# Transformer block with adaptive modulation, attention, pooling mixer and gated FFN

A Trainium2 kernel in raw Bass for eight cores, and a series of changes to it. Each change is traced through the code, then its result is given.

Each core runs one transformer block over 2048 tokens. `Sched` collects a program per engine; `op` and `dma` turn `reads` and `writes` keys into semaphore waits, and `Buf.k` names arena bytes by 256-byte grains, so buffers that share bytes share keys. A five-stage pipeline over `items` projects, normalises, rotates and transposes q and k through PSUM banks 6 and 7. Then 288 attention steps (32 units of 9) run, with pool pieces in bank 6 and `wt_sum` blocks on the Vector engine fitted between them; `wt_sum` forms the remaining modulation vectors from `crow`. The last phase computes the output projection, gated FFN and final norm in two passes of 1024 tokens, with weights streamed through a ring of two buffers.

## The inputs

The reference program's inputs, by name, type and shape, before any split over the cores:

~~~text
x: float32 [8, 2048, 2048]
c: float32 [8, 2048]
ctx: float32 [8, 256, 2048]
c_ctx: float32 [2048]
w_ada: float32 [1, 2048, 12288]
b_ada: float32 [1, 12288]
norm_mix: float32 [1, 2048]
norm_ffn: float32 [1, 2048]
w_in: float32 [1, 2048, 2560]
pool_w: float32 [1, 4, 256, 256]
pool_scale: float32 [1, 1024]
q_norm: float32 [1, 128]
k_norm: float32 [1, 128]
w_out: float32 [1, 2048, 2048]
w_gate: float32 [1, 2048, 5632]
w_up: float32 [1, 2048, 5632]
w_down: float32 [1, 5632, 2048]
final_norm: float32 [2048]
~~~

## The kernel

This version passes the check below. Parts that the changes do not touch are left out, as marked.

~~~python
import contextlib
import math
import numpy as np
import concourse.bass as bass
import concourse.mybir as mybir
from concourse.bass_utils import run_bass_kernel_spmd
F32 = mybir.dt.float32
BF16 = mybir.dt.bfloat16
AF = mybir.ActivationFunctionType
ALU = mybir.AluOpType
AX = mybir.AxisListType
T = 2048
D = 2048
CTX = 256
DFF = 5632
NF = 44
EPS = 1e-6
POOL_WINDOWS = (2, 4, 8, 16)
ENGS = ("pe", "act", "dve", "pool", "sp")
GRAIN = 256
class Sched:
    def __init__(self):
        self.prog = {e: [] for e in ENGS}
        self.cnt = {}
        self.lastw = {}
        self.readers = {}
        self.seen = {e: {} for e in ENGS}
# ... lines 28 to 38 left out
        def add(k, v):
            if toks.get(k, 0) < v:
                toks[k] = v
# ... lines 42 to 56 left out
    def _emit_waits(self, eng, toks, skip_self):
        for k in sorted(toks):
            v = toks[k]
            if k == eng and skip_self:
                continue
            if self.seen[eng].get(k, 0) >= v:
                continue
            self.seen[eng][k] = v
            self.prog[eng].append(("wait", k, v))
# ... lines 66 to 74 left out
    def op(self, eng, fns, reads=(), writes=()):
        if callable(fns):
            fns = [fns]
        reads, writes = self._flat(reads), self._flat(writes)
        toks = self._collect(eng, reads, writes)
        self._emit_waits(eng, toks, skip_self=(eng == "pe"))
        self.cnt[eng] = self.cnt.get(eng, 0) + 1
        tok = (eng, self.cnt[eng])
        self.prog[eng].append(("op", fns, eng, 1))
        self._record(tok, reads, writes)
        return tok
    def dma(self, queue, out, in_, group, reads=(), writes=(), slow=False):
        reads, writes = self._flat(reads), self._flat(writes)
        toks = self._collect(queue, reads, writes)
        if self.cnt.get(group, 0) > 0:
            toks[group] = self.cnt[group]
        self._emit_waits(queue, toks, skip_self=False)
        self.cnt[group] = self.cnt.get(group, 0) + 16
        tok = (group, self.cnt[group])
        self.prog[queue].append(("op", [lambda e, o=out, i=in_: e.dma_start(out=o, in_=i, allow_slow_non_contiguous=True) if slow else e.dma_start(out=o, in_=i)], group, 16))
        self._record(tok, reads, writes)
        return tok
    def final_wait(self, eng, groups):
        toks = {g: self.cnt[g] for g in groups if self.cnt.get(g, 0) > 0}
        self._emit_waits(eng, toks, skip_self=False)
    def generate(self, nc):
        keys = [k for k, v in self.cnt.items() if v > 0]
        with contextlib.ExitStack() as st:
            sems = {k: st.enter_context(nc.semaphore("s_" + str(k))) for k in keys}
# ... lines 104 to 116 left out
            block.tensor(run("pe"))
            block.scalar(run("act"))
            block.vector(run("dve"))
            block.gpsimd(run("pool"))
            block.sync(run("sp"))
class Buf:
    def __init__(self, arena, width, off, shape, dt):
# ... lines 124 to 126 left out
        for d in shape[1:]:
            nb *= d
        assert off % 4 == 0 and nb % 4 == 0 and off + nb <= width * 4, (off, shape)
        self.nb = nb
        self.end = off + nb
        a = arena[:, off // 4:(off + nb) // 4]
        if dt != F32:
            a = a.bitcast(dt)
        if len(shape) == 3:
            a = a.rearrange("p (a b) -> p a b", a=shape[1])
        elif len(shape) == 4:
            a = a.rearrange("p (a b c) -> p a b c", a=shape[1], b=shape[2])
        self.ap = a
    def k(self, *sel):
        dims = self.shape[1:]
        sel = list(sel) + [None] * (len(dims) - len(sel))
        runs = [(0, 1)]
        for d, s in zip(dims, sel):
            lo, hi = (0, d) if s is None else ((s, s + 1) if isinstance(s, int) else s)
            if (lo, hi) == (0, d):
                runs = [(b * d, n * d) for b, n in runs]
            else:
                runs = [((b + i) * d + lo, hi - lo) for b, n in runs for i in range(n)]
        out = set()
        for b, n in runs:
            a0 = self.off + b * self.esz
            a1 = a0 + n * self.esz
            out.update(range(a0 // GRAIN, (a1 - 1) // GRAIN + 1))
        return sorted(out)
def build_program():
    nc = bass.Bass("TRN2", target_bir_lowering=False)
    def din(name, shape):
        return nc.dram_tensor(name, list(shape), F32, kind="ExternalInput").ap()
    x_d = din("x", [T, D])
    ctx_d = din("ctx", [CTX, D])
    cc_d = din("cc", [128, 2, 16])
    wada_d = din("wada", [8, 128, 16, 512])
    wadat_d = din("wadat", [64, 128, D])
    bcol_d = din("bcol", [128, 96])
    vecs_d = din("vecs", [128, 40])
    gqk_d = din("gqk", [2, 128])
    fn_d = din("fn", [D])
    win_d = din("win", [5, 128, 16, 512])
    pw_d = din("pw", [128, 4, 2, 256])
    wo_d = din("wo", [8, 128, 4096])
    wgu_d = din("wgu", [NF, 128, 4096])
    wd_d = din("wd", [16, 128, 11 * 512])
    cmat_d = din("cmat", [128, 21, 128])
    rope_d = din("rope", [128, 2, 16, 64])
    pfix_d = din("pfix", [128, 4, 2, 8])
    crow_d = nc.dram_tensor("crow", [128, 16], F32, kind="Internal").ap()
    grow_d = nc.dram_tensor("grow", [2, 128, 16], F32, kind="Internal").ap()
    out_d = nc.dram_tensor("out", [T, D], F32, kind="ExternalOutput").ap()
    s = Sched()
    with contextlib.ExitStack() as st:
        ARENA_W = 53200
        arena = st.enter_context(nc.sbuf_tensor("arena", [128, ARENA_W], F32))
        P = [st.enter_context(nc.psum_tensor("ps%d" % i, [128, 1024], F32)) for i in range(4)]
        def buf(off, shape, dt):
            return Buf(arena, ARENA_W, off, shape, dt)
        def bank(b):
            return P[b // 2][:, (b % 2) * 512:(b % 2) * 512 + 512]
        def bank_bf(b, n):
            return bank(b).bitcast(BF16)[:, 0:n * 128].rearrange("p (a b) -> p a b", a=n)
        def ps(b):
            return ("ps", b)
        O_QT, O_CP, O_GB, O_SM, O_OV = 0, 32768, 65536, 90112, 93696
        QT = buf(O_QT, [128, 8, T], BF16)
        CP = buf(O_CP, [128, 8, T], BF16)
        GB = buf(O_GB, [128, 3, D], F32)
        small = {"o": O_SM}
        def sm(shape, dt):
            b = buf(small["o"], shape, dt)
            small["o"] += b.nb
            assert small["o"] <= O_OV
            return b.ap
# ... lines 203 to 208 left out
        sc2 = sm([128, 16, 2], BF16)
        cc = sm([128, 2, 16], F32)
        stat = sm([128, 64], F32)
        pfix = sm([128, 4, 2, 8], F32)
# ... lines 213 to 217 left out
        def cat(j):
            return (CP, j) if j < 8 else (QT, j - 8)
        def cat_ap(j, c0, c1):
            b_, jj = cat(j)
            return b_.ap[:, jj, c0:c1]
        def cat_k(j, c0, c1):
            b_, jj = cat(j)
            return b_.k(jj, (c0, c1))
        HX = [buf(O_OV + g * 16384, [128, 16, 512], BF16) for g in range(4)]
        U = [buf(O_OV + 65536 + i * 16384, [128, 16, 512], BF16) for i in range(2)]
        kT = buf(O_OV + 98304, [128, 2, T + CTX], BF16)
        V = buf(O_OV + 107520, [128, 18, 2, 130], BF16)
        gS = buf(O_OV + 116992, [128, 2, 128], F32)
        assert V.end <= gS.off and gS.end <= ARENA_W * 4
        wring = [buf(O_CP + i * 16384, [128, 16, 512], BF16) for i in range(2)]
        xt = [buf(O_QT + i * 8192, [128, D], F32) for i in range(2)] + [buf(O_GB + 8192 + i * 8192, [128, D], F32) for i in range(2)]
# ... lines 234 to 245 left out
        wt = [buf(HX[0].off + i * 8192, [128, D], F32) for i in range(3)]
        crow = buf(HX[0].off + 24576, [128, D], F32)
        o = HX[2].off
        bands = buf(o, [128, 20, 128], BF16); o += 5120
        poolw = buf(o, [128, 4, 2, 256], BF16); o += 4096
        assert o <= HX[2].end
        o = HX[3].off
        pooled = [buf(o + i * 2048, [128, 2, 512], BF16) for i in range(2)]; o += 4096
        E = [buf(o + i * 2048, [128, 1024], BF16) for i in range(4)]; o += 8192
        osb = [buf(o + i * 1024, [128, 512], BF16) for i in range(2)]; o += 2048
        assert o <= HX[3].end
        x1 = buf(O_OV, [128, 8, D], F32)
        o = x1.end
        ring = [buf(o + i * 11264, [128, 5632], BF16) for i in range(2)]; o += 22528
        sg = [buf(o + i * 2048, [128, 512], F32) for i in range(2)]; o += 4096
        tmp3 = [buf(o + i * 2048, [128, 512], F32) for i in range(2)]; o += 4096
        actT = buf(o, [128, 11, 1024], BF16)
        xn3 = [buf(o + 4096 + i * 4096, [128, D], BF16) for i in range(4)]; o += 22528
        assert o <= ARENA_W * 4, o
        s.dma("sp", cc, cc_d, "g_cc", writes=["cc"])
        s.dma("sp", bcol, bcol_d, "g_sm0", writes=["bcol"])
        s.dma("sp", vecs, vecs_d, "g_sm1", writes=["vecs"])
        s.dma("pool", ident, cmat_d[:, 0, :], "g_id", writes=["ident"])
        s.op("act", lambda e: e.activation(out=sc2[:, :, 0], in_=cc[:, 0, :], func=AF.Silu), reads=["cc"], writes=["sc2a"])
        s.op("act", lambda e: e.activation(out=sc2[:, :, 1], in_=cc[:, 1, :], func=AF.Silu), reads=["cc"], writes=["sc2b"])
        s.op("act", lambda e: e.activation(out=cc[:, 0, :], in_=cc[:, 0, :], func=AF.Silu), reads=["cc"], writes=["cc"])
        def wada_mods(ch, slot, b):
            part = ch // 4
            base = part * 16 + (ch % 4) * 4
            modps = bank(b)[:, 0:128].rearrange("p (a b) -> p a b", b=2)
            def piece(blk):
                s.op("pe", [lambda e, kc=kc: e.matmul(modps[:, base + blk, :], lhsT=slot.ap[:, kc, blk * 128:(blk + 1) * 128], rhs=sc2[:, kc, :],
                                                      start=(kc == 0), stop=(kc == 15)) for kc in range(16)],
                     reads=[slot.k(), "sc2a", "sc2b"], writes=[ps(b)])
                if blk == 3:
                    s.op("dve", lambda e: e.tensor_tensor(out=modsb[:, base:base + 4, :], in0=modps[:, base:base + 4, :],
                                                          in1=bcol[:, base:base + 4].unsqueeze(2).to_broadcast([128, 4, 2]), op=ALU.add),
                         reads=[ps(b), "bcol"], writes=["mod%d" % part, ("mod", ch)])
            return [lambda blk=blk: piece(blk) for blk in range(4)]
        def win_load(n, sl, after=()):
            s.dma("pool", wring[sl].ap, win_d[n], "g_w%d" % sl, reads=after, writes=[wring[sl].k()])
        def wada_load(ch, dst, group, after=()):
            s.dma("pool", dst.ap, wada_d[ch], group, reads=after, writes=[dst.k()])
        def row_src(k):
            return x_d[k * 128:(k + 1) * 128, :] if k < 16 else ctx_d[(k - 16) * 128:(k - 15) * 128, :]
        def xt_of(k):
            return xt[k % 4] if k < 16 else xt[k - 14]
        def xn_of(k):
            return xn[k % 8] if k < 16 else xn[k - 10]
        def x_load(k, after=()):
            t_ = xt_of(k)
            s.dma("pool", t_.ap, row_src(k), "g_x%d" % xt.index(t_), reads=after, writes=[t_.k()])
        def x_rows(k):
            t_, n_ = xt_of(k), xn_of(k)
            sl = k % 4
            ss, rs = xst[:, sl:sl + 1], xst[:, 4 + sl:5 + sl]
            s.op("act", lambda e: e.activation(out=n_.ap, in_=t_.ap, func=AF.Square, accum_out=ss), reads=[t_.k()], writes=[n_.k(), ("ss", sl)])
            s.op("act", lambda e: e.activation(out=ss, in_=ss, func=AF.Sqrt, scale=1.0 / D, bias=EPS), reads=[("ss", sl)], writes=[("ss", sl)])
            s.op("dve", lambda e: e.reciprocal(out=rs, in_=ss), reads=[("ss", sl)], writes=[("rs", sl)])
            s.op("dve", lambda e: e.tensor_scalar(out=n_.ap, in0=t_.ap, scalar1=rs, scalar2=None, op0=ALU.mult), reads=[t_.k(), ("rs", sl)], writes=[n_.k(), ("row", k)])
        tcnt = {"i": 0}
        def x_turn(g, jp):
            nt = 4 if g < 4 else 2
            b = 4 + tcnt["i"] % 3
            W = nt * 128
# ... lines 311 to 324 left out
            else:
                s.op("act", lambda e: e.activation(out=dst, in_=src, func=AF.Copy), reads=[ps(b)], writes=[dk])
            tcnt["i"] += 1
        def scale_win(slot, kcs):
            for kc in kcs:
                s.op("dve", lambda e, kc=kc: e.tensor_scalar(out=slot.ap[:, kc, :], in0=slot.ap[:, kc, :], scalar1=ABv[:, 0, kc:kc + 1], scalar2=None, op0=ALU.mult),
                     reads=[slot.k(kc), ("AB0", kc // 4)], writes=[slot.k(kc)])
        def modulate(g):
            a = 0 if g < 4 else 1
            for j in range(16):
                h_ = HX[g] if g < 4 else hxc
                v, vk = h_.ap[:, j, :], h_.k(j)
                s.op("dve", lambda e, j=j, v=v: e.tensor_scalar(out=v, in0=v, scalar1=ABv[:, a, j:j + 1], scalar2=modsb[:, j, a:a + 1], op0=ALU.mult, op1=ALU.add),
                     reads=[vk, ("AB%d" % a, j // 4), ("mod", j // 4)], writes=[vk])
        def inproj(slot, t, b, kcs=range(16), ctx=False):
            src, t = (hxc, t) if ctx else (HX[t // 4], t % 4)
            s.op("pe", [lambda e, kc=kc: e.matmul(bank(b), lhsT=src.ap[:, kc, t * 128:(t + 1) * 128], rhs=slot.ap[:, kc, :], start=(kc == 0), stop=(kc == 15)) for kc in kcs],
                 reads=[slot.k((kcs[0], kcs[-1] + 1)), src.k((kcs[0], kcs[-1] + 1), (t * 128, (t + 1) * 128))], writes=[ps(b)])
        def u_out(n, t, b):
            u_ = U[n]
            if t % 2:
                s.op("dve", lambda e: e.tensor_copy(out=u_.ap[:, t, :], in_=bank(b)), reads=[ps(b)], writes=[u_.k(t)])
            else:
                s.op("act", lambda e: e.activation(out=u_.ap[:, t, :], in_=bank(b), func=AF.Copy), reads=[ps(b)], writes=[u_.k(t)])
        ascale = [wring[1], HX[2], HX[3], ashift[0]]
        for k in range(4):
            x_load(k)
        wada_load(4, ascale[0], "g_a0")
        s.dma("sp", gqk[:, 0, :], gqk_d[0].partition_broadcast(128), "g_sm0", writes=["gq"])
        s.dma("sp", gqk[:, 1, :], gqk_d[1].partition_broadcast(128), "g_sm1", writes=["gk"])
        s.dma("sp", pfix, pfix_d, "g_pfix", writes=["pfix"])
        s.dma("sp", crow_d, cc[:, 0, :], "g_cr", reads=["cc"], writes=["crow"])
        for k in range(4):
            x_rows(k)
            x_load(k + 4)
        win_load(0, 0)
        for c in range(1, 4):
            wada_load(4 + c, ascale[c], "g_a%d" % c)
        for jp in range(8):
            x_turn(0, jp)
        for k in range(4, 8):
            x_rows(k)
            x_load(k + 4)
        KT = 7
        for c in range(4):
            for piece in wada_mods(4 + c, ascale[c], 7):
                piece()
# ... lines 372 to 389 left out
        def shift_chunk(c):
            for piece in wada_mods(c, ashift[c % 2], 7):
                piece()
# ... lines 393 to 397 left out
        for t in range(KT, 16):
# ... lines 399 to 414 left out
            if t == 9:
                for k in (16, 17):
                    x_load(k)
                s.dma("pool", rope.ap, rope_d, "g_rope", writes=[rope.k()])
                wada_load(0, ashift[0], "g_a3")
            if t == 12:
# ... lines 421 to 457 left out
        def g_tables(n):
            kind, t, _ = items[n]
            a = 0 if kind == "q" else 1
            tb = tabs[n % 4]
            cv = rope.ap[:, 0, t, :].unsqueeze(2).to_broadcast([128, 64, 2])
# ... lines 463 to 469 left out
        def nh_of(n):
            return 4 if items[n][0] == "q" else 2
        def st_mm(n):
            kind, t, wn = items[n]
            inproj(wring[slots[wn]], t, (n + 4) % 6, ctx=(kind == "c"))
            if kind in "qk":
                g_tables(n)
        def st_square(n):
            kind, t, wn = items[n]
            b = (n + 4) % 6
            W = nh_of(n) * 128
            s.op("act", lambda e: e.activation(out=junk.ap[:, 0:W], in_=bank(b)[:, 0:W], func=AF.Square), reads=[ps(b)], writes=[junk.k((0, W))])
        def st_reduce(n):
            nh = nh_of(n)
            ss = sqs[n % 3][:, 0:nh]
            s.op("dve", lambda e: e.tensor_reduce(out=ss, in_=junk.ap[:, 0:nh * 128].rearrange("p (h d) -> p h d", h=nh), axis=AX.X, op=ALU.add),
                 reads=[junk.k((0, nh * 128))], writes=[("sqs", n % 3)])
            s.op("act", lambda e: e.activation(out=ss, in_=ss, func=AF.Sqrt, scale=1.0 / 128, bias=EPS), reads=[("sqs", n % 3)], writes=[("sqs", n % 3)])
        def st_scale(n):
            kind, t, wn = items[n]
            nh, b = nh_of(n), (n + 4) % 6
            ss, rq = sqs[n % 3][:, 0:nh], rqs[n % 3][:, 0:nh]
            if kind in "kc":
                kt = t if kind == "c" else 2 + t
                s.op("act", lambda e: e.activation(out=V.ap[:, kt, :, 0:128], in_=bank(b)[:, 256:512].rearrange("p (g d) -> p g d", g=2), func=AF.Copy),
                     reads=[ps(b)], writes=[V.k(kt)])
            s.op("dve", lambda e: e.reciprocal(out=rq, in_=ss), reads=[("sqs", n % 3)], writes=[("rqs", n % 3)])
            s.op("act", [lambda e, h=h: e.activation(out=qn[n % 2].ap[:, h * 128:(h + 1) * 128], in_=bank(b)[:, h * 128:(h + 1) * 128], func=AF.Copy, scale=rq[:, h:h + 1])
                         for h in range(nh)],
                 reads=[ps(b), ("rqs", n % 3)], writes=[qn[n % 2].k()])
        def st_rope(n, part):
            kind, t, wn = items[n]
            nh = nh_of(n)
            W = nh * 128
            q_, tb = qn[n % 2], tabs[n % 4]
            q3 = q_.ap[:, 0:W].rearrange("p (h d) -> p h d", h=nh)
            q4 = q_.ap[:, 0:W].rearrange("p (h i t) -> p h i t", h=nh, t=2)
            r_ = qr[n % 2]
            if kind == "c":
                if part == 0:
                    s.op("dve", lambda e: e.tensor_tensor(out=r_.ap[:, 0:W].rearrange("p (h d) -> p h d", h=nh), in0=q3, in1=gqk[:, 1, :].unsqueeze(1).to_broadcast([128, nh, 128]), op=ALU.mult),
                         reads=[q_.k(), "gk"], writes=[r_.k()])
                return
            if part == 0:
                s.op("dve", lambda e: e.tensor_tensor(out=t1.ap[:, 0:W].rearrange("p (h d) -> p h d", h=nh), in0=q3, in1=tb.ap[:, 0, :].unsqueeze(1).to_broadcast([128, nh, 128]), op=ALU.mult),
                     reads=[q_.k(), tb.k(0)], writes=[t1.k()])
            elif part == 1:
                s.op("dve", lambda e: e.tensor_tensor(out=t2.ap[:, 0:W].rearrange("p (h i t) -> p h i t", h=nh, t=2), in0=q4[:, :, :, ::-1],
                                                      in1=tb.ap[:, 1, :].rearrange("p (i t) -> p i t", t=2).unsqueeze(1).to_broadcast([128, nh, 64, 2]), op=ALU.mult),
                     reads=[q_.k(), tb.k(1)], writes=[t2.k()])
            else:
                s.op("dve", lambda e: e.tensor_tensor(out=r_.ap[:, 0:W], in0=t1.ap[:, 0:W], in1=t2.ap[:, 0:W], op=ALU.add),
                     reads=[t1.k(), t2.k()], writes=[r_.k()])
        def st_turn(n):
            b = 6 + n % 2
            pT = bank_bf(b, nh_of(n))
            s.op("pe", [lambda e, h=h: e.transpose(out=pT[:, h, :], in_=qr[n % 2].ap[:, h * 128:(h + 1) * 128], identity=ident) for h in range(nh_of(n))],
                 reads=[qr[n % 2].k(), "ident"], writes=[ps(b)])
        def st_out(n):
            kind, t, wn = items[n]
            b = 6 + n % 2
            if kind == "q":
                h0 = (wn - 2) * 4
                dst, dk = QT.ap[:, h0:h0 + 4, t * 128:(t + 1) * 128], QT.k((h0, h0 + 4), (t * 128, (t + 1) * 128))
            else:
                c = t * 128 if kind == "c" else CTX + t * 128
                dst, dk = kT.ap[:, :, c:c + 128], kT.k(None, (c, c + 128))
            pT = bank_bf(b, nh_of(n))
            s.op("act", lambda e: e.activation(out=dst, in_=pT, func=AF.Copy), reads=[ps(b)], writes=[dk])
        def wt_load(blk):
            if blk < 64:
                s.dma("sp", wt[blk % 3].ap, wadat_d[blk], "g_wt%d" % (blk % 3), writes=[wt[blk % 3].k()])
        def wt_sum(blk):
            w_ = wt[blk % 3]
            s.op("dve", lambda e: e.scalar_tensor_tensor(out=w_.ap, in0=w_.ap, scalar=1.0, in1=crow.ap, op0=ALU.mult, op1=ALU.mult, accum_out=modf[:, blk:blk + 1]),
                 reads=[w_.k(), crow.k()], writes=[w_.k(), ("mf", blk)])
            wt_load(blk + 3)
            if blk % 16 == 15:
                q = blk // 16
                mv = modf[:, 16 * q:16 * q + 16]
                s.op("dve", lambda e: e.tensor_tensor(out=mv, in0=mv, in1=bcol[:, 32 + 16 * q:48 + 16 * q], op=ALU.add),
                     reads=[("mf", i) for i in range(16 * q, 16 * q + 16)] + ["bcol"], writes=[("mfp", q)])
                if q in (0, 3):
                    gi = q // 3
                    s.dma("pool", grow_d[gi], mv, "g_gr", reads=[("mfp", q)], writes=[("grow", gi)])
                    s.dma("pool", GB.ap[:, 2, :], grow_d[gi].rearrange("p b -> (p b)").partition_broadcast(128), "g_gb", reads=[("grow", gi)], writes=[GB.k(2)])
                    s.op("pool", lambda e: e.tensor_copy(out=GB.ap[:, gi, :].rearrange("q (b p) -> q b p", b=16), in_=GB.ap[:, 2, :].rearrange("q (p b) -> q b p", b=16)),
                         reads=[GB.k(2)], writes=[GB.k(gi)])
        def pool_pieces(idx):
            g, i = idx // 4, idx % 4
            w = POOL_WINDOWS[g]
            pl = pooled[idx % 2]
            Ug = U[g // 2]
            def window(kc, b):
                c0 = (g % 2) * 256 + kc * 128
                fns, rk = [], []
                for tb in range(4):
                    tblk = 4 * i + tb
                    lst = [(tblk, 3 if tblk == 0 else (4 if tblk == 15 else 0))]
                    if tblk > 0:
                        lst.append((tblk - 1, 1))
                    if tblk < 15:
                        lst.append((tblk + 1, 2))
                    for li, (sb_, bt) in enumerate(lst):
                        rk += Ug.k(sb_, (c0, c0 + 128))
                        fns.append(lambda e, tb=tb, sb_=sb_, bt=bt, li=li, nl=len(lst):
                                   e.matmul(bank(b)[:, tb * 128:(tb + 1) * 128], lhsT=Ug.ap[:, sb_, c0:c0 + 128], rhs=bands.ap[:, g * 5 + bt, :], start=(li == 0), stop=(li == nl - 1)))
                s.op("pe", fns, reads=[rk, bands.k()], writes=[ps(b)])
                s.op("dve", lambda e: e.tensor_scalar(out=pl.ap[:, kc, :], in0=bank(b), scalar1=1.0 / w, scalar2=None, op0=ALU.mult), reads=[ps(b)], writes=[pl.k(kc)])
                if i in (0, 3):
                    lo, e_ = (0, 0) if i == 0 else (504, 1)
                    s.op("dve", lambda e: e.tensor_tensor(out=pl.ap[:, kc, lo:lo + 8], in0=bank(b)[:, lo:lo + 8], in1=pfix[:, g, e_, :], op=ALU.mult),
                         reads=[ps(b), "pfix"], writes=[pl.k(kc)])
            def mix(dc, b):
                c = g * 2 + dc
                s.op("pe", [lambda e, kc=kc: e.matmul(bank(b), lhsT=poolw.ap[:, g, kc, dc * 128:(dc + 1) * 128], rhs=pl.ap[:, kc, :], start=(kc == 0), stop=(kc == 1)) for kc in range(2)],
                     reads=[poolw.k(g), pl.k()], writes=[ps(b)])
                s.op("dve", lambda e: e.tensor_scalar(out=CP.ap[:, c, i * 512:(i + 1) * 512], in0=bank(b), scalar1=vecs[:, 32 + c:33 + c], scalar2=None, op0=ALU.mult),
                     reads=[ps(b), "vecs"], writes=[CP.k(c, (i * 512, (i + 1) * 512))])
            return [lambda: window(0, 6), lambda: window(1, 6), lambda: mix(0, 6), lambda: mix(1, 6)]
        units = [(i, h) for i in range(4) for h in range(8)]
        steps = [(u, pr) for u in range(32) for pr in range(9)]
        ot = P[2][:].rearrange("p (a c) -> p a c", a=2)
        def emit_qk(si):
            u, pr = steps[si]
            i, h = units[u]
            pp = si % 2
            s.op("pe", [lambda e, c=c: e.matmul(P[pp][:, c * 512:(c + 1) * 512], lhsT=kT.ap[:, h // 4, (2 * pr + c) * 128:(2 * pr + c + 1) * 128],
                                                rhs=QT.ap[:, h, i * 512:(i + 1) * 512], start=True, stop=True) for c in range(2)],
                 reads=[kT.k(h // 4, (2 * pr * 128, (2 * pr + 2) * 128)), QT.k(h, (i * 512, (i + 1) * 512))], writes=[ps(2 * pp), ps(2 * pp + 1)])
            s.op("act", lambda e: e.activation(out=E[si % 4].ap, in_=P[pp][:], func=AF.Exp), reads=[ps(2 * pp), ps(2 * pp + 1)], writes=[E[si % 4].k()])
        def emit_pv(si):
            u, pr = steps[si]
            i, h = units[u]
            g = h // 4
            Eb = E[si % 4]
            fns = []
            for c in range(2):
                ch = 2 * pr + c
                for qb in range(4):
                    fns.append(lambda e, c=c, ch=ch, qb=qb: e.matmul(bank(4 + qb // 2)[:, (qb % 2) * 129:(qb % 2) * 129 + 129],
                                                                     lhsT=Eb.ap[:, c * 512 + qb * 128:c * 512 + (qb + 1) * 128], rhs=V.ap[:, ch, g, 0:129],
                                                                     start=(ch == 0 and qb % 2 == 0), stop=(ch == 17), skip_group_check=True))
            s.op("pe", fns, reads=[Eb.k(), V.k((2 * pr, 2 * pr + 2))], writes=[ps(4), ps(5)])
            if pr == 8:
                r_, ob = rD[u % 2], osb[u % 2]
                s.op("dve", lambda e: e.reciprocal(out=r_.rearrange("p (a b) -> p a b", a=2), in_=ot[:, :, 128:258:129]), reads=[ps(4), ps(5)], writes=[("rD", u % 2)])
                s.op("dve", lambda e: e.tensor_tensor(out=ob.ap.rearrange("p (a b c) -> p a b c", a=2, b=2), in0=ot[:, :, 0:258].rearrange("p a (b c) -> p a b c", b=2)[:, :, :, 0:128],
                                                      in1=r_.rearrange("p (a b) -> p a b", a=2).unsqueeze(3).to_broadcast([128, 2, 2, 128]), op=ALU.mult),
                     reads=[ps(4), ps(5), ("rD", u % 2)], writes=[ob.k()])
        def emit_ot(u):
            i, h = units[u]
            ob = osb[u % 2]
            pT = bank_bf(7, 4)
            s.op("pe", [lambda e, qb=qb: e.transpose(out=pT[:, qb, :], in_=ob.ap[:, qb * 128:(qb + 1) * 128], identity=ident) for qb in range(4)],
                 reads=[ob.k(), "ident"], writes=[ps(7)])
            s.op("dve", lambda e: e.tensor_copy(out=QT.ap[:, h, i * 512:(i + 1) * 512], in_=bank(7).bitcast(BF16)[:, 0:512]), reads=[ps(7)], writes=[QT.k(h, (i * 512, (i + 1) * 512))])
        fill = {}
        for u in range(0, 32, 2):
            for at, f in zip((1, 6, 10, 15) if u else (5, 8, 11, 15), pool_pieces(u // 2)):
                fill[u * 9 + at] = f
        at_si = {"i": -1}
        wn = {"i": 0}
        def attention_step():
            si = at_si["i"]
            at_si["i"] += 1
            if si + 1 < len(steps):
                emit_qk(si + 1)
            if si in fill:
                fill[si]()
            if si >= 1:
                emit_pv(si - 1)
            if si >= 9 and si < len(steps) and steps[si][1] == 4:
                emit_ot(steps[si][0] - 1)
            if 0 <= si < len(steps) and steps[si][1] in ((2, 4, 7) if steps[si][0] % 2 else (2, 4)) and steps[si][0] > 0 and wn["i"] < 64:
                wt_sum(wn["i"])
                wn["i"] += 1
        NI = len(items)
        for n in range(NI + 4):
            def has(m):
                return 0 <= m < NI
            if has(n):
                st_mm(n)
                if n == 17:
                    win_load(3, 0)
                if n == NI - 7:
                    s.dma("sp", crow.ap, crow_d.rearrange("p b -> (p b)").partition_broadcast(128), "g_sm0", reads=["crow"], writes=[crow.k()])
                    for blk in range(3):
                        wt_load(blk)
                if n == NI - 3:
                    s.dma("pool", poolw.ap, pw_d, "g_pw", writes=[poolw.k()])
                    s.dma("pool", bands.ap, cmat_d[:, 1:21, :], "g_bands", writes=[bands.k()])
            if has(n - 1):
                st_square(n - 1)
            if has(n - 4):
                st_out(n - 4)
            if has(n - 2):
                st_rope(n - 2, 0)
            if has(n - 1):
                st_reduce(n - 1)
            if has(n - 2):
                st_rope(n - 2, 1)
            if has(n - 1):
                st_scale(n - 1)
            if has(n - 2):
                st_rope(n - 2, 2)
            for _ in range((1, 1, 2, 2)[n - NI] if n >= NI else 0):
                attention_step()
            if has(n - 3):
                st_turn(n - 3)
        while at_si["i"] <= len(steps):
            attention_step()
        emit_ot(31)
        s.dma("sp", GB.ap[:, 2, :], fn_d.partition_broadcast(128), "g_sm0", writes=[GB.k(2)])
        s.op("dve", lambda e: e.scalar_tensor_tensor(out=ABv[:, 2, :], in0=modf[:, 32:48], scalar=1.0, in1=vecs[:, 16:32], op0=ALU.add, op1=ALU.mult),
             reads=[("mfp", 2), "vecs"], writes=["AB2"])
        items3 = []
        for p in range(2):
            items3 += [("wo", k) for k in range(8)]
            for q in range(4):
                items3 += [("wgu", 11 * q + f) for f in range(11)] + [("wd", 4 * q + n) for n in range(4)]
        r3 = {"next": 0, "cons": 0}
        def ring3_load():
            i = r3["next"]
            if i >= len(items3):
                return
            kind, k = items3[i]
            src = {"wo": wo_d, "wgu": wgu_d, "wd": wd_d}[kind][k]
            W = 5632 if kind == "wd" else 4096
            s.dma("pool", ring[i % 2].ap[:, 0:W], src, "g_r3_%d" % (i % 2), writes=[ring[i % 2].k((0, W))])
            r3["next"] += 1
        def ring3_take():
            i = r3["cons"]
            r3["cons"] += 1
            return ring[i % 2]
        ssp = stat[:, 16:48].rearrange("p (a b) -> p a b", a=8)
        tcount = {"i": 0}
        def evac_residual(b, t, n, gidx, squares):
# ... lines 708 to 713 left out
            if squares:
                s.op("act", lambda e: e.activation(out=jb.ap, in_=xs, func=AF.Square, accum_out=ssp[:, t, n:n + 1]), reads=[x1.k(t, cr)], writes=[jb.k(), ("ssp", t, n)])
        def rstd_of(t):
            ss, rs = stat[:, 48 + t:49 + t], stat[:, 56 + t:57 + t]
            s.op("dve", lambda e: e.tensor_reduce(out=ss, in_=ssp[:, t, :], axis=AX.X, op=ALU.add), reads=[("ssp", t, n_) for n_ in range(4)], writes=[("ss3", t)])
            s.op("act", lambda e: e.activation(out=ss, in_=ss, func=AF.Sqrt, scale=1.0 / D, bias=EPS), reads=[("ss3", t)], writes=[("ss3", t)])
            s.op("dve", lambda e: e.reciprocal(out=rs, in_=ss), reads=[("ss3", t)], writes=[("rs3", t)])
            return rs
        def x1_load(p, t):
            r0 = p * 1024 + t * 128
            s.dma("sp", x1.ap[:, t, :], x_d[r0:r0 + 128, :], "g_x3%d" % (t % 2), writes=[x1.k(t)])
        def outproj_part(c0, n, kh, slot, tiles):
            w3 = slot.ap[:, 0:4096].rearrange("p (k c) -> p k c", k=8)
            for t in tiles:
                tr = (c0 + t * 128, c0 + (t + 1) * 128)
                s.op("pe", [lambda e, kc=kc, t=t, tr=tr: e.matmul(bank(t), lhsT=cat_ap(kh * 8 + kc, *tr), rhs=w3[:, kc, :],
                                                                  start=(kh == 0 and kc == 0), stop=(kh == 1 and kc == 7)) for kc in range(8)],
                     reads=[slot.k((0, 4096))] + [cat_k(kh * 8 + kc, *tr) for kc in range(8)], writes=[ps(t)])
                if kh == 1:
                    evac_residual(t, t, n, 0, True)
        def normalize(st_):
            for q_ in range(4):
                t = st_ * 4 + q_
                rs = rstd_of(t)
                s.op("act", lambda e, t=t, q_=q_, rs=rs: e.activation(out=xn3[q_].ap, in_=x1.ap[:, t, :], func=AF.Copy, scale=rs),
                     reads=[("rs3", t), x1.k(t)], writes=[xn3[q_].k()])
        def transposed(c0, st_, jh, b0):
            cr = (c0 + st_ * 512, c0 + (st_ + 1) * 512)
            for jp in range(4):
                b = b0 + jp
                for half in range(2):
                    j = jh * 8 + 2 * jp + half
                    dst = bank(b).bitcast(BF16)[:, half * 512:half * 512 + 512]
                    s.op("pe", [lambda e, j=j, q_=q_, dst=dst: e.transpose(out=dst[:, q_ * 128:(q_ + 1) * 128], in_=xn3[q_].ap[:, j * 128:(j + 1) * 128], identity=ident)
                                for q_ in range(4)],
                         reads=[xn3[q_].k((j * 128, (j + 1) * 128)) for q_ in range(4)] + ["ident"], writes=[ps(b)])
                for half in range(2):
                    j = jh * 8 + 2 * jp + half
# ... lines 752 to 757 left out
                    else:
                        s.op("act", lambda e, j=j, src=src, hf=hf: e.activation(out=hf, in_=src, func=AF.Identity, scale=ABv[:, 2, j:j + 1], bias=modf[:, 16 + j:17 + j]),
                             reads=[ps(b), "AB2", ("mfp", 1)], writes=[cat_k(j, *cr)])
        unit = {"i": 0}
        def gate_up(c0, fl, st_, slot):
# ... lines 763 to 771 left out
            ar = (st_ * 512, (st_ + 1) * 512)
            s.op("act", lambda e: e.activation(out=sgb.ap, in_=bank(gb_), func=AF.Silu), reads=[ps(gb_)], writes=[sgb.k()])
            s.op("dve", lambda e: e.tensor_tensor(out=actT.ap[:, fl, ar[0]:ar[1]], in0=bank(ub_), in1=sgb.ap, op=ALU.mult),
                 reads=[ps(ub_), sgb.k()], writes=[actT.k(fl, ar)])
# ... lines 776 to 779 left out
        for p in range(2):
# ... lines 781 to 825 left out
            for t in range(8):
                rs = rstd_of(t)
                s.op("dve", lambda e, t=t, rs=rs: e.scalar_tensor_tensor(out=x1.ap[:, t, :], in0=x1.ap[:, t, :], scalar=rs, in1=GB.ap[:, 2, :], op0=ALU.mult, op1=ALU.mult),
                     reads=[x1.k(t), ("rs3", t), GB.k(2)], writes=[x1.k(t)])
                s.dma("sp", out_d[c0 + t * 128:c0 + (t + 1) * 128, :], x1.ap[:, t, :], "g_st%d" % (t % 2), reads=[x1.k(t)])
                if p == 0 and t >= 1:
                    x1_load(1, t - 1)
            if p == 0:
                x1_load(1, 7)
        s.final_wait("sp", ["g_st0", "g_st1"])
        s.generate(nc)
    return nc
# ... lines 838 to 857 left out
        pfix[:, g, 0, :] = 1.0 / cnt_first[0:8]
        pfix[:, g, 1, :] = 1.0 / cnt_last[120:128]
    return cm, pfix
def _rope_tables():
    n_rows = T // 64
    rows = np.repeat(np.arange(n_rows, dtype=np.float32), 64)
    cols = np.tile(np.arange(64, dtype=np.float32), n_rows)
    freqs = (np.float32(10000.0) ** (-np.arange(0, 64, 2, dtype=np.float32) / np.float32(64))).astype(np.float32)
    ang = np.concatenate([rows[:, None] * freqs, cols[:, None] * freqs], axis=-1).astype(np.float32)
    cos = np.cos(ang).astype(np.float32).reshape(16, 128, 64).transpose(1, 0, 2)
    sin = np.sin(ang).astype(np.float32).reshape(16, 128, 64).transpose(1, 0, 2)
    return np.ascontiguousarray(np.stack([cos, sin], axis=1))
def _prep_shared(c_ctx, w_ada, b_ada, norm_mix, norm_ffn, w_in, pool_w, pool_scale, q_norm, k_norm, w_out, w_gate, w_up, w_down, final_norm):
    f = np.float32
    wada = np.ascontiguousarray(np.asarray(w_ada, f)[0][:, 0:2 * D].reshape(16, 128, 8, 512).transpose(2, 1, 0, 3))
    wadat = np.ascontiguousarray(np.asarray(w_ada, f)[0][:, 2 * D:].T.reshape(64, 128, 16, 128).transpose(0, 1, 3, 2)).reshape(64, 128, D)
    ba = np.asarray(b_ada, f)[0].reshape(6, 16, 128)
    bcol = np.ascontiguousarray(ba.reshape(96, 128).T)
    vecs = np.zeros((128, 40), f)
    vecs[:, 0:16] = np.asarray(norm_mix, f)[0].reshape(16, 128).T
    vecs[:, 16:32] = np.asarray(norm_ffn, f)[0].reshape(16, 128).T
    vecs[:, 32:40] = np.asarray(pool_scale, f)[0].reshape(8, 128).T
    gqk = np.ascontiguousarray(np.stack([np.asarray(q_norm, f)[0], np.asarray(k_norm, f)[0]]))
    win = np.ascontiguousarray(np.asarray(w_in, f)[0].reshape(16, 128, 5, 512).transpose(2, 1, 0, 3))
    pw = np.ascontiguousarray(np.asarray(pool_w, f)[0].reshape(4, 2, 128, 256).transpose(2, 0, 1, 3))
    wo = np.asarray(w_out, f)[0].reshape(2, 8, 128, 4, 512).transpose(3, 0, 2, 1, 4)
    wo = np.ascontiguousarray(wo).reshape(8, 128, 4096)
    wg = np.asarray(w_gate, f)[0].reshape(16, 128, NF, 128).transpose(2, 1, 0, 3)
    wu = np.asarray(w_up, f)[0].reshape(16, 128, NF, 128).transpose(2, 1, 0, 3)
    wgu = np.ascontiguousarray(np.stack([wg, wu], axis=2)).reshape(NF, 128, 4096)
    wd = np.asarray(w_down, f)[0].reshape(4, 11, 128, 4, 512).transpose(0, 3, 2, 1, 4)
    wd = np.ascontiguousarray(wd).reshape(16, 128, 11 * 512)
    cm, pfix = _pool_consts()
    return dict(wada=wada, wadat=wadat, bcol=bcol, vecs=vecs, gqk=gqk, fn=np.ascontiguousarray(np.asarray(final_norm, f)), win=win, pw=pw,
                wo=wo, wgu=wgu, wd=wd, cmat=cm, rope=_rope_tables(), pfix=pfix)
def make_in_maps(x, c, ctx, c_ctx, **wts):
    shared = _prep_shared(c_ctx, **wts)
    x = np.asarray(x, np.float32)
    c = np.asarray(c, np.float32)
    ctx = np.asarray(ctx, np.float32)
    c_ctx = np.asarray(c_ctx, np.float32)
    maps = []
    for b in range(8):
        cc = np.ascontiguousarray(np.stack([c[b].reshape(16, 128).T, c_ctx.reshape(16, 128).T], axis=1))
        m = dict(shared)
        m["x"] = np.ascontiguousarray(x[b])
        m["ctx"] = np.ascontiguousarray(ctx[b])
        m["cc"] = cc
        maps.append(m)
    return maps
def kernel(x, c, ctx, c_ctx, w_ada, b_ada, norm_mix, norm_ffn, w_in, pool_w, pool_scale, q_norm, k_norm,
           w_out, w_gate, w_up, w_down, final_norm):
    in_maps = make_in_maps(x, c, ctx, c_ctx, w_ada=w_ada, b_ada=b_ada, norm_mix=norm_mix, norm_ffn=norm_ffn, w_in=w_in,
                           pool_w=pool_w, pool_scale=pool_scale, q_norm=q_norm, k_norm=k_norm, w_out=w_out,
                           w_gate=w_gate, w_up=w_up, w_down=w_down, final_norm=final_norm)
    nc = build_program()
    res = run_bass_kernel_spmd(nc, in_maps, core_ids=list(range(8)))
    return np.stack([np.asarray(r["out"], np.float32) for r in res.results], axis=0)
~~~

## The check

Each version is built for the chip and then run in the instruction-level simulator with its race detector on. The run must end, and the outputs must be finite and agree with the reference within bounds. A version can fail by a data race (a PSUM bank conflict among them), a semaphore race, a deadlock, NaN or inf, wrong values, a read of memory that it has not written, or a refusal by the build. The simulator fills memory that was never written with NaN and refuses most reads of bytes that still belong to an earlier tile.

## Change 1, to the kernel above

~~~diff
--- before.py
+++ after.py
@@ -174,7 +174,7 @@
     cmat_d = din("cmat", [128, 21, 128])
     rope_d = din("rope", [128, 2, 16, 64])
     pfix_d = din("pfix", [128, 4, 2, 8])
-    crow_d = nc.dram_tensor("crow", [128, 16], F32, kind="Internal").ap()
+    crow_d = din("crow", [D])
     grow_d = nc.dram_tensor("grow", [2, 128, 16], F32, kind="Internal").ap()
     out_d = nc.dram_tensor("out", [T, D], F32, kind="ExternalOutput").ap()
     s = Sched()
@@ -268,7 +268,6 @@
         s.dma("pool", ident, cmat_d[:, 0, :], "g_id", writes=["ident"])
         s.op("act", lambda e: e.activation(out=sc2[:, :, 0], in_=cc[:, 0, :], func=AF.Silu), reads=["cc"], writes=["sc2a"])
         s.op("act", lambda e: e.activation(out=sc2[:, :, 1], in_=cc[:, 1, :], func=AF.Silu), reads=["cc"], writes=["sc2b"])
-        s.op("act", lambda e: e.activation(out=cc[:, 0, :], in_=cc[:, 0, :], func=AF.Silu), reads=["cc"], writes=["cc"])
         def wada_mods(ch, slot, b):
             part = ch // 4
             base = part * 16 + (ch % 4) * 4
@@ -353,7 +352,6 @@
         s.dma("sp", gqk[:, 0, :], gqk_d[0].partition_broadcast(128), "g_sm0", writes=["gq"])
         s.dma("sp", gqk[:, 1, :], gqk_d[1].partition_broadcast(128), "g_sm1", writes=["gk"])
         s.dma("sp", pfix, pfix_d, "g_pfix", writes=["pfix"])
-        s.dma("sp", crow_d, cc[:, 0, :], "g_cr", reads=["cc"], writes=["crow"])
         for k in range(4):
             x_rows(k)
             x_load(k + 4)
@@ -626,7 +624,7 @@
             s.op("dve", lambda e: e.tensor_copy(out=QT.ap[:, h, i * 512:(i + 1) * 512], in_=bank(7).bitcast(BF16)[:, 0:512]), reads=[ps(7)], writes=[QT.k(h, (i * 512, (i + 1) * 512))])
         fill = {}
         for u in range(0, 32, 2):
-            for at, f in zip((1, 6, 10, 15) if u else (5, 8, 11, 15), pool_pieces(u // 2)):
+            for at, f in zip((1, 6, 10, 15), pool_pieces(u // 2)):
                 fill[u * 9 + at] = f
         at_si = {"i": -1}
         wn = {"i": 0}
@@ -641,7 +639,7 @@
                 emit_pv(si - 1)
             if si >= 9 and si < len(steps) and steps[si][1] == 4:
                 emit_ot(steps[si][0] - 1)
-            if 0 <= si < len(steps) and steps[si][1] in ((2, 4, 7) if steps[si][0] % 2 else (2, 4)) and steps[si][0] > 0 and wn["i"] < 64:
+            if 0 <= si < len(steps) and steps[si][1] in ((2, 4, 7) if steps[si][0] % 2 else (2, 4)) and wn["i"] < 64:
                 wt_sum(wn["i"])
                 wn["i"] += 1
         NI = len(items)
@@ -653,9 +651,11 @@
                 if n == 17:
                     win_load(3, 0)
                 if n == NI - 7:
-                    s.dma("sp", crow.ap, crow_d.rearrange("p b -> (p b)").partition_broadcast(128), "g_sm0", reads=["crow"], writes=[crow.k()])
+                    s.dma("sp", crow.ap, crow_d.partition_broadcast(128), "g_sm0", writes=[crow.k()])
                     for blk in range(3):
                         wt_load(blk)
+                if n == NI - 1:
+                    s.op("act", lambda e: e.activation(out=crow.ap, in_=crow.ap, func=AF.Silu), reads=[crow.k()], writes=[crow.k()])
                 if n == NI - 3:
                     s.dma("pool", poolw.ap, pw_d, "g_pw", writes=[poolw.k()])
                     s.dma("pool", bands.ap, cmat_d[:, 1:21, :], "g_bands", writes=[bands.k()])
@@ -870,7 +870,7 @@
 def _prep_shared(c_ctx, w_ada, b_ada, norm_mix, norm_ffn, w_in, pool_w, pool_scale, q_norm, k_norm, w_out, w_gate, w_up, w_down, final_norm):
     f = np.float32
     wada = np.ascontiguousarray(np.asarray(w_ada, f)[0][:, 0:2 * D].reshape(16, 128, 8, 512).transpose(2, 1, 0, 3))
-    wadat = np.ascontiguousarray(np.asarray(w_ada, f)[0][:, 2 * D:].T.reshape(64, 128, 16, 128).transpose(0, 1, 3, 2)).reshape(64, 128, D)
+    wadat = np.ascontiguousarray(np.asarray(w_ada, f)[0][:, 2 * D:].T).reshape(64, 128, D)
     ba = np.asarray(b_ada, f)[0].reshape(6, 16, 128)
     bcol = np.ascontiguousarray(ba.reshape(96, 128).T)
     vecs = np.zeros((128, 40), f)
@@ -903,6 +903,7 @@
         m["x"] = np.ascontiguousarray(x[b])
         m["ctx"] = np.ascontiguousarray(ctx[b])
         m["cc"] = cc
+        m["crow"] = np.ascontiguousarray(c[b])
         maps.append(m)
     return maps
 def kernel(x, c, ctx, c_ctx, w_ada, b_ada, norm_mix, norm_ffn, w_in, pool_w, pool_scale, q_norm, k_norm,
~~~

The change replaces the DRAM scratch `crow_d` by an input holding the raw row, applies Silu to `crow` on chip, stores `wadat` in natural order, and starts pool pieces and `wt_sum` earlier in unit 0. Two things are to be checked: whether `wadat` and the Silu'd `crow` agree in column order at the first `wt_sum`, and whether bank 6 is drained by `st_out` before the first `window` writes it.

After the diff `wadat` is `w_ada[:, 2 * D:].T` reshaped to `(64, 128, D)`, so position k of a row holds the weight of input k. `m["crow"]` is `c[b]` in natural order, and `crow_d.partition_broadcast(128)` puts c[k] at position k of every partition. `wt_sum` multiplies position by position, so the orders agree. The load is issued at `n == NI - 7`, the single Silu at `n == NI - 1` on `crow.k()`, and the first `wt_sum`, at si = 2, reads `crow.k()` after both.

`QT` takes 2 x 16 items and `kT` 18, so NI is 50, and item n uses bank 6 + n % 2. The last item in bank 6 is 48: `st_turn(48)` at n = 51, `st_out(48)` early in n = 52. The counts (1, 1, 2, 2) give si = -1, then 0, then 1 and 2, then 3 and 4. `fill[1]`, the first `window`, therefore follows `st_out(48)` within n = 52, and its `writes=[ps(6)]` meets that `reads=[ps(b)]`. `st_turn(49)` uses bank 7, next written by `emit_ot` at si = 13.

Verdict: it passes the check.

Result: the version passed the check.

## Change 2, on top of change 1

~~~diff
--- before.py
+++ after.py
@@ -260,7 +260,7 @@
         sg = [buf(o + i * 2048, [128, 512], F32) for i in range(2)]; o += 4096
         tmp3 = [buf(o + i * 2048, [128, 512], F32) for i in range(2)]; o += 4096
         actT = buf(o, [128, 11, 1024], BF16)
-        xn3 = [buf(o + 4096 + i * 4096, [128, D], BF16) for i in range(4)]; o += 22528
+        xn3 = [buf(o + 6144 + i * 4096, [128, D], BF16) for i in range(4)]; o += 22528
         assert o <= ARENA_W * 4, o
         s.dma("sp", cc, cc_d, "g_cc", writes=["cc"])
         s.dma("sp", bcol, bcol_d, "g_sm0", writes=["bcol"])
@@ -673,10 +673,10 @@
                 st_scale(n - 1)
             if has(n - 2):
                 st_rope(n - 2, 2)
-            for _ in range((1, 1, 2, 2)[n - NI] if n >= NI else 0):
-                attention_step()
             if has(n - 3):
                 st_turn(n - 3)
+            if n >= NI:
+                attention_step()
         while at_si["i"] <= len(steps):
             attention_step()
         emit_ot(31)
~~~

The change moves the four `xn3` buffers 2048 bytes further into the `actT` region, and runs one `attention_step` after `st_turn` in each of the last four pipeline iterations. Two things are to be checked: whether `xn3` ends within the 22528 bytes reserved for `actT`, and whether `st_out` reads each transposed item from bank 6 before a pool `window` writes that bank.

`actT` is [128, 11, 1024] in BF16: 11 slices of 2048 bytes, 22528 in all. Four `xn3` buffers of 4096 bytes from 6144 end at 6144 + 16384 = 22528, exactly the reserved end. They cover slices 3 to 10. Each `wgu` item stands once per pass in `items3` and the ring has two buffers, so slice 2 or later can be computed only when the weights of slice 0 have served both token halves; the second half needs what `transposed` produced from `xn3`. Slices 3 to 10 are therefore written after the last read.

With 2 x 16 q items and 18 k items NI is 50, and item 48 is the last in bank 6. At n = 50 the step is si = -1. At n = 51 `st_turn(48)` fills bank 6 and si = 0 follows, for which `fill` has no entry. At n = 52 `st_out(48)` reads bank 6, `st_turn(49)` fills bank 7, and then si = 1 runs `fill[1]`, the first `window`. Its `writes=[ps(6)]` comes after that read, so the scheduler makes it wait.

Verdict: it passes the check.

Result: the version passed the check.

## Change 3, on top of change 2

~~~diff
--- before.py
+++ after.py
@@ -260,7 +260,7 @@
         sg = [buf(o + i * 2048, [128, 512], F32) for i in range(2)]; o += 4096
         tmp3 = [buf(o + i * 2048, [128, 512], F32) for i in range(2)]; o += 4096
         actT = buf(o, [128, 11, 1024], BF16)
-        xn3 = [buf(o + 6144 + i * 4096, [128, D], BF16) for i in range(4)]; o += 22528
+        xn3 = [buf(o + 4096 + i * 4096, [128, D], BF16) for i in range(4)]; o += 22528
         assert o <= ARENA_W * 4, o
         s.dma("sp", cc, cc_d, "g_cc", writes=["cc"])
         s.dma("sp", bcol, bcol_d, "g_sm0", writes=["bcol"])
~~~

The change moves the start of the four `xn3` buffers from 6144 to 4096 bytes into the `actT` region. Two things are to be checked: whether no `actT` slice that `gate_up` writes before `transposed` has read `xn3` shares bytes with it, and whether all four buffers stay within the region reserved for `actT`.

A slice of `actT` is 1024 BF16 values, 2048 bytes, so slices 0 and 1 fill bytes 0 to 4095 and `xn3` from 4096 shares bytes with slices 2 to 9. `items3` lists each `wgu` item once per pass, and `ring` has two buffers. The weights of slice 2 take the buffer of slice 0, so slice 0 must first have been computed for both values of `st_`. The half `st_` = 1 multiplies the columns that `transposed` writes for `st_` = 1, over both values of `jh`, which together read every column of all four `xn3` buffers. Only slices 0 and 1 can be written while `xn3` is still needed, and they end where it begins. Later writes to slices 2 to 9 carry `actT.k(fl, ar)`, whose grains coincide with those of `xn3[q_].k`, so they wait for the transposes.

Four buffers of 128 x 2048 BF16 take 4 x 4096 = 16384 bytes per partition. They run from 4096 to 20480, inside the 22528 bytes by which `o` advances, with slice 10 lying above them. Both the reserve and the arena assertion keep their values.

Verdict: it passes the check.

Result: the version passed the check.

## Change 4, on top of change 1

~~~diff
--- before.py
+++ after.py
@@ -639,7 +639,7 @@
                 emit_pv(si - 1)
             if si >= 9 and si < len(steps) and steps[si][1] == 4:
                 emit_ot(steps[si][0] - 1)
-            if 0 <= si < len(steps) and steps[si][1] in ((2, 4, 7) if steps[si][0] % 2 else (2, 4)) and wn["i"] < 64:
+            if 0 <= si < len(steps) and steps[si][1] in ((2, 4, 7) if steps[si][0] % 2 else (2, 4)) and steps[si][0] > 0 and wn["i"] < 64:
                 wt_sum(wn["i"])
                 wn["i"] += 1
         NI = len(items)
@@ -673,10 +673,10 @@
                 st_scale(n - 1)
             if has(n - 2):
                 st_rope(n - 2, 2)
-            for _ in range((1, 1, 2, 2)[n - NI] if n >= NI else 0):
-                attention_step()
             if has(n - 3):
                 st_turn(n - 3)
+            for _ in range(1 if n == NI else (2 if n > NI else 0)):
+                attention_step()
         while at_si["i"] <= len(steps):
             attention_step()
         emit_ot(31)
~~~

The change keeps `wt_sum` out of unit 0 and moves the drain iterations' `attention_step` calls after `st_turn`, one at `n == NI` and two in each later iteration. Two things are to be checked: whether `st_out` reads the transposes that `st_turn` left in bank 6 before the first pool `window` writes that bank, and whether the remaining steps still run all 64 `wt_sum` blocks.

`QT` needs 2 x 16 items of four heads and `kT` 18, so NI is 50. Item n is transposed into bank 6 + n % 2 by `st_turn` at iteration n + 3 and read by `st_out` at n + 4. Item 48 is the last in bank 6: written at n = 51, due to be read at n = 52. The new loop runs one step at n = 50, si = -1, and two at n = 51, si = 0 and si = 1, both after `st_turn(48)`. `fill[1]` is `window(0, 6)`, so at n = 51 its matmuls with `start=(li == 0)` overwrite all 512 fp32 columns of bank 6. Both writers are on the same engine, and no reader of item 48 has been issued, so nothing holds them back.

At n = 52 `st_out(48)` reads `bank_bf(6, ...)`: fp32 pool sums taken as pairs of BF16. The low half of an fp32 word is mantissa bits, and where its exponent field is all ones it reads as an infinity or a NaN. Item 48's real values are gone.

The `wt_sum` count is safe: units 1 to 31 offer 16 x 3 + 15 x 2 = 78 places for 64 blocks.

Verdict: it produces NaN or inf.

Result: the version produced NaN or inf.

~~~text
NonfiniteError: ps3 has 1 nonfinite elements, 0.00152587890625%
~~~

## Change 5, to the kernel above

~~~diff
--- before.py
+++ after.py
@@ -268,7 +268,6 @@
         s.dma("pool", ident, cmat_d[:, 0, :], "g_id", writes=["ident"])
         s.op("act", lambda e: e.activation(out=sc2[:, :, 0], in_=cc[:, 0, :], func=AF.Silu), reads=["cc"], writes=["sc2a"])
         s.op("act", lambda e: e.activation(out=sc2[:, :, 1], in_=cc[:, 1, :], func=AF.Silu), reads=["cc"], writes=["sc2b"])
-        s.op("act", lambda e: e.activation(out=cc[:, 0, :], in_=cc[:, 0, :], func=AF.Silu), reads=["cc"], writes=["cc"])
         def wada_mods(ch, slot, b):
             part = ch // 4
             base = part * 16 + (ch % 4) * 4
~~~

The change removes the activation that applies Silu in place to `cc[:, 0, :]`, leaving the two that write `sc2`. Two things are to be checked: whether the row that reaches `crow` through `crow_d` is the Silu of the conditioning vector when `wt_sum` multiplies by it, and whether the `g_cr` store of `cc` still waits for the `g_cc` load.

The two remaining activations write `sc2[:, :, 0]` and `sc2[:, :, 1]`; neither alters `cc`. After the diff `cc[:, 0, :]` is the plain c from `cc_d`, and the `g_cr` line stores that to `crow_d`. The load at `n == NI - 7` copies it into `crow`, and no later line applies a function to `crow`. `wt_sum` then sums `w_.ap` times `crow`, so each column of `modf` is the product of the modulation weights with c, where the block needs Silu(c). The weights in `wadat` are columns from 2 * D on, while `sc2` serves only the first 2 * D through `wada_mods`. Four of the six modulation vectors are therefore wrong: the two gates copied to `GB`, the FFN shift `modf[:, 16 + j:17 + j]`, and the FFN scale in `AB2`.

The store keeps its order. `reads=["cc"]` finds the `g_cc` load, which has `writes=["cc"]`, as the last writer and waits for its count of 16, so it sends loaded data. All values stay finite, but gates and FFN modulation are computed from the wrong vector, and the output departs from the reference.

Verdict: it gives wrong values.

Result: the version gave wrong values.

~~~text
output 0 (8, 2048, 2048): relative error 3.552e-01 (under 2e-2 is asked for); farthest at (4, 651, 548): -6.4469218254089355 for -1.1400411128997803
~~~

## Change 6, on top of change 2

~~~diff
--- before.py
+++ after.py
@@ -260,7 +260,7 @@
         sg = [buf(o + i * 2048, [128, 512], F32) for i in range(2)]; o += 4096
         tmp3 = [buf(o + i * 2048, [128, 512], F32) for i in range(2)]; o += 4096
         actT = buf(o, [128, 11, 1024], BF16)
-        xn3 = [buf(o + 6144 + i * 4096, [128, D], BF16) for i in range(4)]; o += 22528
+        xn3 = [buf(o + 4096 + i * 4096, [128, D], BF16) for i in range(4)]; o += 22528
         assert o <= ARENA_W * 4, o
         s.dma("sp", cc, cc_d, "g_cc", writes=["cc"])
         s.dma("sp", bcol, bcol_d, "g_sm0", writes=["bcol"])
@@ -870,7 +870,7 @@
 def _prep_shared(c_ctx, w_ada, b_ada, norm_mix, norm_ffn, w_in, pool_w, pool_scale, q_norm, k_norm, w_out, w_gate, w_up, w_down, final_norm):
     f = np.float32
     wada = np.ascontiguousarray(np.asarray(w_ada, f)[0][:, 0:2 * D].reshape(16, 128, 8, 512).transpose(2, 1, 0, 3))
-    wadat = np.ascontiguousarray(np.asarray(w_ada, f)[0][:, 2 * D:].T).reshape(64, 128, D)
+    wadat = np.ascontiguousarray(np.asarray(w_ada, f)[0][:, 2 * D:].T.reshape(64, 128, 16, 128).transpose(0, 1, 3, 2)).reshape(64, 128, D)
     ba = np.asarray(b_ada, f)[0].reshape(6, 16, 128)
     bcol = np.ascontiguousarray(ba.reshape(96, 128).T)
     vecs = np.zeros((128, 40), f)
~~~

The change moves the start of `xn3` from 6144 back to 4096 bytes into the `actT` region, and packs each `wadat` row on the host with its 16 by 128 axes transposed. Two things are to be checked: whether `xn3` shares no bytes with `actT` slices written before its last read, and whether each `wadat` row has the same element order as `crow` in `wt_sum`.

Four `xn3` buffers of 4096 bytes from 4096 end at 20480 of 22528 and share bytes with slices 2 to 9 of `actT`. A ring of two buffers holds each `wgu` item once per pass, so slice 2 can be written only after slice 0 has been computed for both token halves, which needs every transpose out of `xn3`. This place holds.

The new `wadat` line reshapes each row to (16, 128) as [b, p] and transposes it, so position p * 16 + b of a row holds the weight of input b * 128 + p. In the version it starts from `m["crow"]` is `c[b]` as it stands, and `crow_d.partition_broadcast(128)` loads it in that order, so position k of `crow` is Silu(c[k]). `wt_sum` multiplies position by position. Position 1 pairs Silu(c[1]) with the weight of input 128; position 16 pairs Silu(c[16]) with that of input 1. The two indices agree only where 15p = 127b, at positions 0 and 2047. Every column of `modf` is thus a finite sum in which 2046 of the 2048 pairs are mismatched, and the gates, FFN scale and FFN shift built from it are wrong.

Verdict: it gives wrong values.

Result: the version gave wrong values.

~~~text
output 0 (8, 2048, 2048): relative error 3.804e-01 (under 2e-2 is asked for); farthest at (2, 1026, 2027): -0.8608609437942505 for 4.167011737823486
~~~

## Change 7, to the kernel above

~~~diff
--- before.py
+++ after.py
@@ -653,9 +653,11 @@
                 if n == 17:
                     win_load(3, 0)
                 if n == NI - 7:
-                    s.dma("sp", crow.ap, crow_d.rearrange("p b -> (p b)").partition_broadcast(128), "g_sm0", reads=["crow"], writes=[crow.k()])
+                    s.dma("sp", crow.ap, crow_d.partition_broadcast(128), "g_sm0", writes=[crow.k()])
                     for blk in range(3):
                         wt_load(blk)
+                if n == NI - 1:
+                    s.op("act", lambda e: e.activation(out=crow.ap, in_=crow.ap, func=AF.Silu), reads=[crow.k()], writes=[crow.k()])
                 if n == NI - 3:
                     s.dma("pool", poolw.ap, pw_d, "g_pw", writes=[poolw.k()])
                     s.dma("pool", bands.ap, cmat_d[:, 1:21, :], "g_bands", writes=[bands.k()])
~~~

The change loads `crow` from `crow_d.partition_broadcast(128)` without the rearrange or the `reads=["crow"]`, and adds an in-place Silu on `crow` at `n == NI - 1`. Two things are to be checked: whether the broadcast of `crow_d` matches the shape of `crow.ap` and is ordered after the `g_cr` store, and whether Silu is applied exactly once to the values `wt_sum` uses.

`crow_d` is [128, 16], so the broadcast gives 128 x 16 = 2048 floats per partition in memory order p * 16 + b, the count of `crow.ap` and the order of `wadat`. The order in time rested on a key: the `g_cr` store has `writes=["crow"]`, and the load had `reads=["crow"]`. Without it the load's tokens are the earlier count of `g_sm0` and the earlier users of the grains in `crow.k()`. No other line reads the key `"crow"`, and `g_cr` has no second DMA, so no engine ever waits on that semaphore. Store and load are both issued from `sp`, but the Trainium skill, page "DMA: Bandwidth & Descriptors", says that one queue does not order a DMA that reads what an earlier one writes; only a wait on the first one's completion does. The load reads `crow_d` unordered against the store: a data race.

There is a second fault. `cc[:, 0, :]` already gets Silu in place before the store, so the activation at `n == NI - 1` makes `crow` Silu(Silu(c)). The unordered load, at `n == NI - 7`, is met first.

Verdict: it fails with a data race.

Result: the version failed with a data race.

~~~text
RaceCondition: Single-core race (core 0)
READ(crow) without proper synchronization with prior op WRITE(crow) that updates s_g_cr to 16, but this READ only waited on s_g_cr >= 0. Both are SDMA packets (numbered per (queue, engine) ring, over the whole run, in the order their producers registered them): prior is packets on HWDGE queue of SP (qSPDynamicHW) engines 0,1,2,3,4,5,6,7,8,9,10,11,12,13,14,15 (#6 on engine 0); current is packets on HWDGE queue of SP (qSPDynamicHW) engines 0,1,2,3,4,5,6,7,8,9,10,11,12,13,14,15 (#7 on engine 0): the two DMAs spray these bytes over their engines differently (or the simulator does not know which en [cut]
[cut]
~~~

## Change 8, on top of change 1

~~~diff
--- before.py
+++ after.py
@@ -639,7 +639,7 @@
                 emit_pv(si - 1)
             if si >= 9 and si < len(steps) and steps[si][1] == 4:
                 emit_ot(steps[si][0] - 1)
-            if 0 <= si < len(steps) and steps[si][1] in ((2, 4, 7) if steps[si][0] % 2 else (2, 4)) and wn["i"] < 64:
+            if 0 <= si < len(steps) and steps[si][1] in ((2, 4, 7) if steps[si][0] % 2 else (2, 4)) and steps[si][0] > 0 and wn["i"] < 64:
                 wt_sum(wn["i"])
                 wn["i"] += 1
         NI = len(items)
@@ -673,10 +673,10 @@
                 st_scale(n - 1)
             if has(n - 2):
                 st_rope(n - 2, 2)
-            for _ in range((1, 1, 2, 2)[n - NI] if n >= NI else 0):
-                attention_step()
             if has(n - 3):
                 st_turn(n - 3)
+            if n >= NI:
+                attention_step()
         while at_si["i"] <= len(steps):
             attention_step()
         emit_ot(31)
~~~

The change keeps `wt_sum` out of unit 0, and runs one `attention_step` after `st_turn` in each of the last four pipeline iterations. Two things are to be checked: whether the units after the first provide enough steps for all 64 `wt_sum` blocks, and whether `st_out` has read the last transposes in bank 6 before the first pool `window` writes that bank.

`wt_sum` now needs `steps[si][0] > 0`. Units 1 to 31 hold 16 odd units with three places, (2, 4, 7), and 15 even units with two, (2, 4): 48 + 30 = 78 for 64 blocks. Units 1 to 24 run 60 blocks and unit 25 three more, so block 63 falls at step 2 of unit 26, and the groups `("mfp", q)` are all formed before `AB2` is computed. The first `wt_sum`, at si = 11, reads `crow.k()` after the Silu issued at `n == NI - 1`.

`QT` takes 32 items and `kT` 18, so NI is 50, and item n uses bank 6 + n % 2. Item 48 is the last in bank 6. At n = 50 the step is si = -1. At n = 51 `st_turn(48)` writes bank 6, then si = 0 runs, which has no entry in `fill`. At n = 52 `st_out(48)` reads bank 6, `st_turn(49)` writes bank 7, and si = 1 runs `fill[1]`, the first `window`, whose `writes=[ps(6)]` waits on that read. At n = 53 `st_out(49)` empties bank 7, long before `emit_ot` first writes it at si = 13.

Verdict: it passes the check.

Result: the version passed the check.
